# A change to a kernel

A Trainium2 kernel in Tile. Each change is traced through the code before it is run; then its result is given, and at the end why.

## The inputs

From the reference program:

~~~python
D_MODEL = 2048
BATCH = 1
SEQ = 256
DEPTH = 2
GRID_W = 64
N_BRANCH = 4
BRANCH_W = D_MODEL // N_BRANCH
SHORT_CONV = 3
HEAD_DIM = 64
N_Q_HEADS = BRANCH_W // HEAD_DIM
N_KV_HEADS = 2
KV_W = N_KV_HEADS * HEAD_DIM
Q_BLOCK = 128
ROPE_THETA = 10000.0
RWKV_N = 64
RWKV_H = BRANCH_W // RWKV_N
DECAY_LORA = 96
ICLR_LORA = 96
LONG_CONV = 31
RMS_EPS = 1e-6
GN_EPS = 64e-5
LN_EPS = 1e-5
SPLIT_SIZES = (
    BRANCH_W, BRANCH_W, BRANCH_W, BRANCH_W,
    BRANCH_W, KV_W, KV_W, BRANCH_W,
    BRANCH_W, BRANCH_W, BRANCH_W, BRANCH_W,
    BRANCH_W, BRANCH_W, BRANCH_W,
    N_BRANCH * D_MODEL,
)
P_IN = 13 * BRANCH_W + 2 * KV_W + N_BRANCH * D_MODEL
kernel_name = "bidir_parallel_hybrid_conv_gqa_rwkv7_conformer"
_first_inputs = setup_inputs
_narrow_inputs = setup_inputs
~~~

The reference program's inputs, by name, type and shape:

~~~text
x: float32 [1, 256, 2048]
norm_g: float32 [2, 2048]
w_in: float32 [2, 2048, 15104]
b_gate: float32 [2, 4, 2048]
conv_a_w: float32 [2, 3, 512]
q_norm_g: float32 [2, 64]
k_norm_g: float32 [2, 64]
w0: float32 [2, 2, 512]
w_lora_a: float32 [2, 2, 2048, 96]
w_lora_b: float32 [2, 2, 96, 512]
a0: float32 [2, 2, 512]
a_lora_a: float32 [2, 2, 2048, 96]
a_lora_b: float32 [2, 2, 96, 512]
mu_rkv: float32 [2, 2, 3, 512]
k_k: float32 [2, 512]
k_a: float32 [2, 512]
r_k: float32 [2, 8, 64]
gn_g: float32 [2, 512]
gn_b: float32 [2, 512]
dw_w: float32 [2, 31, 512]
dw_b: float32 [2, 512]
ln_g: float32 [2, 512]
ln_b: float32 [2, 512]
w_branch: float32 [2, 4, 512, 2048]
w_out: float32 [2, 2048, 2048]
final_norm_g: float32 [2048]
~~~

## The kernel

This version passes the check below. Parts that the changes do not touch are left out, as marked.

~~~python
import math
from contextlib import ExitStack, contextmanager
import numpy as np
import concourse.bass as bass
import concourse.tile as tile
from concourse import mybir
from concourse._compat import with_exitstack
F32 = mybir.dt.float32
F32R = mybir.dt.float32r
AF = mybir.ActivationFunctionType
ALU = mybir.AluOpType
AX = mybir.AxisListType
PSUM = bass.MemoryType.PSUM
DRAM = bass.MemoryType.DRAM
P = 128
D = 2048
S = 256
DEPTH = 2
W = 512
KT = D // P
NT = W // P
CH = 64
NCH = S // CH
LORA = 96
DECAY = math.exp(-0.5)
PAR = {}
# ... lines 27 to 32 left out
NPAR = _n
CST = {}
# ... lines 35 to 40 left out
NCST = _n
NKEEP = CST["bdones"]
C_A, C_B, C_C, C_D = 0, 2048, 2048 + 1280, 2048 + 1280 + 2048
C_G = 13 * W + 256
# ... lines 45 to 52 left out
    def hp(base, i):
        return [base + i * 64 + j for j in range(64)] + [base + (i + 4) * 64 + j for j in range(64)]
# ... lines 55 to 68 left out
TILES = tile_order()
SP, DVE, ACT = mybir.EngineType.SP, mybir.EngineType.DVE, mybir.EngineType.Activation
BR_ORDER = (0, 1, 3, 2)
def stream_order():
    t = lambda *names: [("B",) + x[:2] for n in names for x in TILES if x[0] in n]
    m = lambda br: [("M", br, g) for g in range(8)]
    return ([("L", j, 0) for j in range(3)] + t(("c_k", "c_r", "c_v"), ("k", "v"),
                                                ("q", "b_z", "a_cg", "a_x", "a_bg", "a_z"), ("d_gate", "d_val"))
            + [x for y in zip(m(0), m(1)) for x in y] + t(("d_z",)) + m(3) + t(("c_z",)) + m(2) + [("O", 0, g) for g in range(8)])
STREAM = stream_order()
NCHUNK = sum({"L": 2, "B": 2, "M": 5, "O": 4}[x[0]] for x in STREAM)
class Arena:
    U = 32
    def __init__(self, ap, words):
        self.ap, self.n = ap, words // self.U
        self.when = np.zeros(self.n)
        self.used = np.zeros(self.n, bool)
        self.live = {}
        self.peak = 0
    def get(self, words, keep=False, take=True, now=0.0):
        m = -(-words // self.U)
        best = None
# ... lines 91 to 115 left out
    def free(self):
        return int((~self.used).sum()) * self.U
    def put(self, j, m, when):
        self.used[j:j + m] = False
        self.when[j:j + m] = when
class Side:
    def __init__(self, gen, at, lead):
        self.gen, self.at, self.lead, self.alive = gen, at, lead, True
        self.due = self.want = self.net = 0
        self.purse = self
class Engine:
    def __init__(self, k, name):
        self.k, self.name, self.real = k, name, getattr(k.tc.nc, name)
# ... lines 129 to 163 left out
    def __init__(self, k):
        for n in ("tensor", "vector", "scalar", "gpsimd", "sync"):
            setattr(self, n, Engine(k, n))
class Kern:
    AHEAD = 3
    FAR = 1
    INFL = 1.05
    RAW = 9
    BUSY = 1.2
    SLACK = 0.4
    OVER = 1.5
    MM = -1.0
    RUN = 1056
    MC = -0.7
    PM = -1.5
    LN = -3.6
    LEAD = 1.7
    TWAIT = 24.0
    XSTEP = 1.0
    PARTS = 1
    LATE = 3.0
    LEAD_A = 2.0
    LEAD_B = 1.8
    LEAD_D = 1.0
    TAP = 1.0
    DMA = 2.5
    SLABS = 9
    ARENA = (32 + 474 + 32 + 8 - 8 + 16 - 64 + 128 + 16 + 6 - 88 - 16 - 8 - 16 - 32 * FAR - 32 * PARTS - 16) * 32
    def __init__(self, ctx, tc, io):
        self.tc, self.io = tc, io
        self.now = self.due = self.landed = 0.0
        self.clk = {"vector": 0.0, "scalar": 0.0}
        self.ring = [0.0] * 4
        self.rushing = False
        self.next = dict(self.clk)
        self.nc = Clocked(self)
        pool = lambda name, space=None: ctx.enter_context(
            tc.tile_pool(name=name, bufs=1, space=space) if space else tc.tile_pool(name=name, bufs=1))
        self.cst = pool("cst")
        self.wp = pool("wp")
# ... lines 204 to 208 left out
        self.cur = None
        self.arena = Arena(self.cst.tile([P, self.ARENA], F32, name="arena"), self.ARENA)
    def a(self, shape, keep=False):
        words = int(np.prod(shape[1:]))
        if self.cur is None:
            t = self.now
            while not self.arena.get(words, keep, False) and self.now < t + 50:
                self.now += 0.2
                self.pump()
        j, m = self.arena.get(words, keep, now=self.now)
        purse = self.cur.purse if self.cur else None
        if purse:
            purse.net += m * Arena.U
        ap = self.arena.ap[:, j * Arena.U:j * Arena.U + words]
        if len(shape) > 2:
            names = "abcd"[:len(shape) - 1]
            ap = ap.rearrange(f"p ({' '.join(names)}) -> p {' '.join(names)}",
                              **{k: v for k, v in zip(names, shape[1:])})
        self.arena.live[id(ap)] = (ap, m, purse, j)
        return ap
    def room(self, words):
        e = self.cur
        e.want, e.net = 0, 0
        while (self.arena.free() < words + 640 + sum(max(0, x.want - x.net) for x in self.side)
               or not self.arena.get(min(words, self.RUN), take=False)):
            yield 0.4
        e.want = words
    def f(self, *aps):
        for ap in aps:
            _, m, purse, j = self.arena.live.pop(id(ap))
            self.arena.put(j, m, max(self.now, self.due, self.landed + 3.0, *self.clk.values()) + self.OVER)
            if purse:
                purse.net -= m * Arena.U
    def slab(self, shape, dt=F32):
        self.n += 1
        return self.sp.tile(shape, dt, tag="slab", bufs=self.SLABS, name=f"slab_{self.n}")
    def scratch(self, shape):
        self.n += 1
        return self.dr.tile(shape, F32, name=f"scratch_{self.n}")
    def a1(self):
        return self.a([P, S])
    def psum(self, tag, bufs):
        self.n += 1
        return self.ps.tile([P, 512], F32, tag=tag, bufs=bufs, name=f"{tag}_{self.n}")
    def pside(self):
        self.ring = self.ring[1:] + [self.now + 1.5]
        return self.psum("sd", 4)
    def add(self, gen, lead=None):
        e = Side(gen, self.now, lead or self.LEAD)
        if self.cur:
            e.purse = self.cur.purse
        self.side.append(e)
        return e
    @contextmanager
    def rush(self):
        self.rushing = True
        with self.tc.high_priority():
            yield
        self.rushing = False
    def step(self, e):
        self.due = max(self.now, e.due)
        self.landed = 0.0
        self.cur = e
        c = next(e.gen, None)
        self.cur = None
        e.due = max(self.due, self.landed)
        if c is None:
            e.alive = False
            self.side.remove(e)
        else:
            e.at = self.now + c if c > 0 else e.due - c if c < 0 else e.due + self.SLACK
    def pump(self):
        for e in list(self.side):
            if e.at <= self.now and max(self.clk.values()) - self.now < e.lead and self.ring[-3] <= self.now:
                self.step(e)
    def drain(self, e):
        t = self.now
        e.lead = max(e.lead, self.LATE)
        while e.alive:
            if self.now > t + 300:
                raise RuntimeError(f"{e.gen.__name__} is stuck: {self.arena.free()} words free, "
                                   f"{[(x.gen.__name__, x.want, x.net, x.at) for x in self.side]}")
            self.now += 0.2
            self.pump()
    def consts(self):
        nc = self.nc
        self.c = self.cst.tile([P, NKEEP], F32, name="consts")
# ... lines 296 to 301 left out
        for l in range(DEPTH):
            t = self.cst.tile([P, NPAR], F32, name=f"par{l}")
            self.par.append(t)
        e = self.cst.tile([P, 4], F32, name="eps")
        for i, v in enumerate((1e-6, 64e-5, 1e-5)):
            nc.gpsimd.memset(e[:, i:i + 1], v)
        self.e_rms, self.e_gn, self.e_ln = (e[:, i:i + 1] for i in range(3))
        def zeros(name, shape):
            t = self.cst.tile(shape, F32, name=name)
            nc.gpsimd.memset(t, 0.0)
            return t
# ... lines 313 to 317 left out
        self.rd = self.cst.tile([P, NT, NCH, CH], F32, name="rd")
    def pc(self, name, i=0):
        o = PAR[name] + i
        return self.par[self.l][:, o:o + 1]
    def stream(self):
        for l in range(DEPTH):
            for j in range(NCHUNK):
                yield self.io["w"][l, j]
    def wtile(self, tag, bufs, dt=F32):
        self.n += 1
        return self.wp.tile([P, 1024], dt, tag=tag, bufs=bufs, name=f"{tag}_{self.n}")
    def load(self):
        src = next(self.src, None)
        if src is None:
            return False
        raw = self.wtile("raw", 3 + self.FAR)
        with self.tc.high_priority():
            self.nc.sync.dma_start(raw, src)
        self.raws.append(raw)
        return True
# ... lines 338 to 343 left out
        raw = self.raws.pop(0)
        hi = self.wtile("hi", 3, F32R)
# ... lines 346 to 351 left out
    def low(self, w):
        if w[1] is None:
            w[1] = self.wtile("lo", 2, F32R)
            with self.tc.high_priority():
                self.nc.vector.tensor_tensor(w[1], w[2], w[0].bitcast(F32), ALU.subtract)
    def chunk(self):
        while len(self.ready) < self.AHEAD and self.fetch():
            pass
        w = self.ready.pop(0)
        self.low(w)
        if self.ready:
            self.low(self.ready[0])
        return w[:2]
    def passes(self, o, w, xs, first, last):
        nc = self.nc
        hi, lo = w
        for i, (c, x) in enumerate(xs):
            nc.tensor.matmul(o, hi[:, c * P:(c + 1) * P], x[:, 0, :], start=first and i == 0, stop=False)
            nc.tensor.matmul(o, hi[:, c * P:(c + 1) * P], x[:, 1, :], start=False, stop=False)
            self.pump()
        for i, (c, x) in enumerate(xs):
            nc.tensor.matmul(o, lo[:, c * P:(c + 1) * P], x[:, 0, :], start=False, stop=last and i == len(xs) - 1)
            self.pump()
    def wide(self, o, w, xs, first, last):
        nc = self.nc
        hi, lo = w
        for i, (c, x) in enumerate(xs):
            nc.tensor.matmul(o, hi[:, c * P:(c + 1) * P], x, start=first and i == 0, stop=False)
            self.pump()
        for i, (c, x) in enumerate(xs):
            nc.tensor.matmul(o[:, 0], lo[:, c * P:(c + 1) * P], x[:, 0, :], start=False, stop=last and i == len(xs) - 1)
            self.pump()
    def tile_b(self, src):
        self.tiles += 1
        o = self.psum(*(("mb", 1) if self.tiles == 4 else ("mg", 3))).rearrange("p (a t) -> p a t", a=2)
        for j in range(2):
            w = self.chunk()
            self.wide(o, w, [(k % 8, src[k // 4][:, k % 4]) for k in range(j * 8, j * 8 + 8)], j == 0, j == 1)
        return o
    def tile_branch(self, y):
        ps = self.psum("mb", 1)
        w = self.chunk()
        for j in range(2):
            self.passes(ps[:, j * S:(j + 1) * S], w, [(j * NT + k, y[:, k]) for k in range(NT)], True, True)
        return ps.rearrange("p (j t) -> p j t", j=2)
    def whole(self, out, ps):
        nc = self.nc
        with self.tc.high_priority():
            nc.scalar.activation(out, ps[:, 1], AF.Copy)
            nc.vector.tensor_tensor(out, ps[:, 0], out, ALU.add)
        return out
    def operand(self):
        return self.slab([P, 4, 2, S], F32R)
    def split(self, hi, lo, src, scale=1.0):
        nc = self.nc
        nc.scalar.activation(hi, src, AF.Copy, scale=scale)
        nc.vector.scalar_tensor_tensor(lo, src, scale, hi.bitcast(F32), ALU.mult, ALU.subtract)
    def new_rstd(self, sums):
        self.rbc = self.a([P, S], True)
        self.rsqrt(sums, 1.0 / D, self.e_rms, self.rbc)
    def first_x(self):
        nc = self.nc
        self.l = 0
        self.rstd = None
        self.xT = [self.operand() for _ in range(4)]
        self.xs = [self.a([P, 4, S], True) for _ in range(4)]
        with self.tc.high_priority(), self.tc.manual_schedule(engines={SP, ACT, DVE}):
            nc.scalar.dma_start(self.par[0], self.io["par"][0])
            nc.scalar.preload_act_table_set("natural_log")
            raw, hi, lo = self.wtile("raw", 3 + self.FAR), self.wtile("hi", 3, F32R), self.wtile("lo", 2, F32R)
# ... lines 422 to 459 left out
            self.f(sq)
    def late_rstd(self, sq):
        yield 5.0
        sums = self.pside()[:, :S]
        self.nc.tensor.matmul(sums, self.ones, sq[:, 0], start=True, stop=True)
        self.new_rstd(sums)
        self.f(sq)
# ... lines 467 to 475 left out
                    nc.vector.scalar_tensor_tensor(t[:, i], x[:, j + i], self.pc("norm_g", self.hk + i), self.rbc,
                                                   ALU.mult, ALU.mult)
# ... lines 478 to 484 left out
    def evac(self, out, ps):
        self.whole(out, ps)
        if self.raw and self.rstd:
            self.drain(self.rstd)
        if self.raw:
            self.nc.vector.tensor_tensor(out, out, self.rbc, ALU.mult)
    def silu2(self, z):
        nc = self.nc
        s, y = self.a([P, S], True), self.a1()
        self.whole(y, z)
        nc.scalar.activation(s, y, AF.Tanh, scale=0.5)
        nc.vector.scalar_tensor_tensor(s, s, 1.0, y, ALU.add, ALU.mult)
        self.f(y)
        return s
    def finish(self, ys, i, y):
        self.split(ys[:, i, 0, :], ys[:, i, 1, :], y)
    def rsqrt(self, ps, scale, eps, out, made=None):
        nc = self.nc
        def after(i, prev, kind):
            self.tc.add_manual_dep(i.ins, prev.ins.name, mybir.DependencyInfo(kind, mybir.DependencyReason.DATA),
                                   reason="tables")
            return i
        sync, order = mybir.DependencyClass.Sync, mybir.DependencyClass.NoSync
        with self.tc.high_priority():
            if made:
                i = after(nc.scalar.preload_act_table_set("natural_log"), made, sync)
            ln = nc.scalar.activation(out, ps, AF.Ln, scale=scale, bias=eps)
            if made:
                after(ln, i, order)
            i = after(nc.scalar.preload_act_table_set("exp_and_others"), ln, order)
            after(nc.scalar.activation(out, out, AF.Exp, scale=-0.5), i, order)
    def branch_a(self, ys, i, u, bg, z):
        nc = self.nc
        yield from self.room(256)
# ... lines 519 to 524 left out
        yield 0.9
        nc.vector.tensor_tensor(y, y, bg, ALU.mult)
        nc.vector.tensor_tensor(y, y, z, ALU.mult)
        self.finish(ys, i, y)
        self.f(bg, z, y)
        yield 1.1
    def parts(self, x):
        self.n += 1
        n = int(np.prod(x.shape[1:]))
        t = self.wp.tile([P, 2, 512], F32R, tag="part", bufs=self.PARTS, name=f"part_{self.n}")
        hi, lo = t[:, 0, :n], t[:, 1, :n]
        view = lambda a: a.rearrange("p (a t) -> p a t", a=x.shape[1]) if len(x.shape) > 2 else a
        self.nc.scalar.activation(view(hi), x, AF.Copy)
        self.nc.vector.tensor_tensor(view(lo), x, view(hi).bitcast(F32), ALU.subtract)
        return hi, lo
    def exact(self, ps, stationary, parts):
        hi, lo = parts
        self.nc.tensor.matmul(ps, stationary, hi, start=True, stop=False)
        return self.nc.tensor.matmul(ps, stationary, lo, start=False, stop=True)
    def head_rstd(self, x):
        nc = self.nc
        out = self.a1()
        nc.scalar.activation(out, x, AF.Square)
        parts = self.parts(out)
        yield self.PM
        ps = self.pside()[:, :S]
        self.rsqrt(ps, 1.0 / 64, self.e_rms, out, self.exact(ps, self.bdr, parts))
        yield 0
        return out
    def norm_rope(self, x, rs, g, dst):
        nc = self.nc
        xn = self.a1()
        nc.vector.scalar_tensor_tensor(xn, x, g, rs, ALU.mult, ALU.mult)
        t = self.a1()
        nc.vector.tensor_tensor(t, xn, self.cos, ALU.mult)
        parts = self.parts(xn)
        yield self.PM
        ps = self.pside()
        self.exact(ps[:, :S], self.permr, parts)
        nc.vector.tensor_tensor(xn, ps[:, :S], self.sin, ALU.mult)
        for sl, d in dst:
            nc.vector.tensor_tensor(d, t[sl], xn[sl], ALU.add)
        self.f(t, xn)
        yield self.MM
    def branch_b(self, k, v, qz):
        nc = self.nc
        lo, hi = slice(0, 64), slice(64, 128)
        rs = yield from self.head_rstd(k)
        kz = self.kz
# ... lines 574 to 581 left out
        for i in range(NT):
            while len(qz) <= i:
                yield 0.5
            q, bz = qz[i]
            if i == 0:
                ys = self.ys[1] = self.operand()
            yield from self.room(2900)
            rs = yield from self.head_rstd(q)
            qr = self.a1()
            yield from self.norm_rope(q, rs, self.pc("qg"), [(slice(0, P), qr)])
            self.f(q, rs)
            pt = self.a([P, 2, 2, S])
            pes = []
# ... lines 595 to 634 left out
        self.f(vt)
    def conv_d(self, acc, i, u):
        nc = self.nc
        w = lambda j: self.pc("dw_w", j * NT + i)
        a = acc[:, i]
        nc.vector.tensor_scalar(a, u[:, 0:S], w(0), self.dwb2[:, i:i + 1], ALU.mult, ALU.add)
        for j in range(1, 31):
            nc.vector.scalar_tensor_tensor(a, u[:, j:j + S], w(j), a, ALU.mult, ALU.add)
            yield self.TAP
        self.f(u)
    def branch_d(self, acc, convs, dz):
        nc = self.nc
        for i in range(NT):
            while len(convs) <= i:
                yield 0.5
            yield from convs[i]
        while self.merged < 1:
            yield 0.5
        ys = self.ys[3] = self.operand()
        yield 0
        sq = self.a([P, NT, S])
        nc.vector.tensor_tensor(sq[:, 0:2], acc[:, 0:2], acc[:, 2:4], ALU.add)
        nc.vector.tensor_tensor(sq[:, 0], sq[:, 0], sq[:, 1], ALU.add)
        yield self.LN
        ps = self.pside()
        nc.tensor.matmul(ps[:, :S], self.ones, sq[:, 0], start=True, stop=True)
        for i in range(NT):
            nc.vector.scalar_tensor_tensor(acc[:, i], ps[:, :S], -1.0 / W, acc[:, i], ALU.mult, ALU.add)
            nc.scalar.activation(sq[:, i], acc[:, i], AF.Square)
        nc.vector.tensor_tensor(sq[:, 0:2], sq[:, 0:2], sq[:, 2:4], ALU.add)
        nc.vector.tensor_tensor(sq[:, 0], sq[:, 0], sq[:, 1], ALU.add)
        yield self.MM
        ps = self.pside()
        made = nc.tensor.matmul(ps[:, :S], self.ones, sq[:, 0], start=True, stop=True)
        self.f(sq)
        rs = self.a1()
        self.rsqrt(ps[:, :S], 0.25 / W, self.e_ln, rs, made)
        yield 0
        for i in range(NT):
            while len(dz) <= i:
                yield 0.5
            x = self.a1()
            nc.vector.scalar_tensor_tensor(x, acc[:, i], 0.5, rs, ALU.mult, ALU.mult)
            nc.scalar.activation(x, x, AF.Identity, scale=self.pc("ln_g", i), bias=self.pc("ln_b", i))
            t = self.a1()
            nc.scalar.activation(t, x, AF.Tanh, scale=0.5)
            yield 0
            nc.vector.scalar_tensor_tensor(x, t, 1.0, x, ALU.add, ALU.mult)
# ... lines 683 to 688 left out
    def rwkv(self, rkv, tl, cz):
        nc = self.nc
        lo, hi = slice(0, 64), slice(64, 128)
# ... lines 692 to 694 left out
        for d in range(2):
            kb = self.slab([P, NT, NCH, 2, CH])
            rd = self.rd
            dend = self.a([P, NT, NCH], True)
            gs = self.slab([P, NT, NCH, P])
            av2 = self.slab([P, 2, NT, S])
            al, vv = av2[:, 0], av2[:, 1]
            scr = self.scratch([P, NT * NCH, CH])
            flip = lambda x: x[:, ::-1] if d else x
            for p0 in range(0, NT, 2):
                pp = slice(p0, p0 + 2)
                v5 = lambda x: x.rearrange("p a (c t) -> p a c t", c=NCH)
                while self.cv < p0 + 1:
                    yield 0.5
                yield from self.room(3300)
                lbs = []
                for i in range(2):
                    lb = self.a([P, 2, P])
                    nc.gpsimd.dma_start(lb[:LORA], self.io["lorab"][l, d, :, :, (p0 + i) * P:(p0 + i + 1) * P])
                    lbs.append(lb)
                yield 0.3
                r2, k2 = self.a([P, 2, S]), self.a([P, 2, S])
                v2 = vv[:, pp]
                for i in range(2):
                    df = self.a([P, 3, S])
                    for j in range(3):
                        u = rkv[j][:, p0 + i]
                        prv = u[:, S + 1:1:-1] if d else u[:, 0:S]
                        nc.scalar.activation(df[:, j], prv, AF.Copy, scale=self.pc("mu", (d * 3 + j) * NT + p0 + i))
                    yield 0
# ... lines 725 to 733 left out
                for i in range(2):
                    nc.scalar.activation(rs[:, i], k2[:, i], AF.Square, scale=self.pc("k_k", p0 + i))
                yield 0
                for i in range(2):
                    p, lb = p0 + i, lbs[i]
                    ps = self.pside()
                    for j in range(2):
                        nc.tensor.matmul(ps[:, j * S:(j + 1) * S], lb[:LORA, j], tl[j][d][:LORA], start=True, stop=True)
                    self.f(lb)
                    nc.scalar.activation(flip(sg[:, i]), ps[:, :S], AF.Tanh, scale=0.5, bias=self.w0h[:, d * NT + p:d * NT + p + 1])
                    nc.scalar.activation(flip(ai[:, i]), ps[:, S:], AF.Tanh, scale=0.5, bias=self.a0h[:, d * NT + p:d * NT + p + 1])
                    yield 0.8
                parts = self.parts(rs)
                yield self.PM
                ps = self.pside()
                self.exact(ps, self.bdr, parts)
                made = nc.vector.tensor_scalar(rs, ps.rearrange("p (a t) -> p a t", a=2), 1e-24, None, ALU.max)
                self.rsqrt(rs, 1.0, 0.0, rs, made)
                yield 0.8
                nc.vector.tensor_scalar(sg, sg, 0.5, 0.5, ALU.mult, ALU.add)
                for i in range(2):
                    nc.vector.tensor_tensor_scan(sg[:, i], self.scan, sg[:, i], 0.0, ALU.mult, ALU.add)
                pi = self.a([P, 2, NCH, CH + 1])
                nc.vector.memset(pi[:, :, :, 0:1], 1.0)
                nc.scalar.activation(pi[:, :, :, 1:], v5(sg), AF.Exp, scale=-DECAY)
                pv = sg
                nc.scalar.activation(pv, sg, AF.Exp, scale=DECAY)
                yield 1.0
                for i in range(2):
                    nc.vector.scalar_tensor_tensor(rs[:, i], k2[:, i], self.pc("k_k", p0 + i), rs[:, i], ALU.mult, ALU.mult)
                yield 0.6
                nc.vector.scalar_tensor_tensor(v5(al[:, pp]), v5(rs), -1.0, pi[:, :, :, :CH], ALU.mult, ALU.mult)
                nc.vector.scalar_tensor_tensor(rs, ai, 1.0, rs, ALU.add, ALU.mult)
                yield 1.0
# ... lines 768 to 776 left out
                yield 1.0
                nc.vector.tensor_tensor(rd[:, pp], v5(r2), pi[:, :, :, 1:], ALU.mult)
                for i in range(2):
                    nc.vector.scalar_tensor_tensor(r2[:, i], r2[:, i], self.pc("r_k", p0 + i), ai[:, i], ALU.mult, ALU.mult)
                self.f(ai)
                yield 1.0
                nc.scalar.activation(dend[:, pp], pi[:, :, :, CH], AF.Copy)
                self.f(pi)
                yield 0
                parts = self.parts(r2)
                yield self.PM
                ps = self.pside()
                self.exact(ps, self.bdr, parts)
                ps2 = ps.rearrange("p (a t) -> p a t", a=2)
                if d == 0:
                    nc.vector.tensor_tensor(ysum[:, pp], ps2, v2, ALU.mult)
                else:
                    nc.vector.tensor_tensor(r2, ps2, v2, ALU.mult)
                    nc.vector.tensor_tensor(ysum[:, pp], ysum[:, pp], r2[:, :, ::-1], ALU.add)
                self.f(r2)
                for p in (p0, p0 + 1):
# ... lines 798 to 806 left out
                    nc.vector.tensor_tensor(gs[:, p, :, 0:CH], ps4[:, :, 0:CH],
                                            self.mlow[:, None, :].to_broadcast([P, NCH, CH]), ALU.mult)
                    nc.scalar.activation(gs[:, p, :, CH:], ps4[:, :, CH:], AF.Copy)
                    nc.gpsimd.dma_start(scr[:, p * NCH:(p + 1) * NCH], gs[:, p, :, CH:])
                    yield 0.8
            self.f(tl[0][d], tl[1][d])
            if d == 1:
                self.f(*rkv)
            self.cur.want = 0
            yield 4.0
            yield from self.room(2400)
            mb = self.a([P, 32, 32])
            for h in range(2):
                for b in range(2):
                    q0, r0 = (h * 2 + b) * 16, h * 64 + b * 32
                    nc.gpsimd.dma_start(mb[q0:q0 + 16], scr[r0:r0 + 32, :, b * 32:b * 32 + 32].rearrange("r n c -> n r c"))
            xi = self.a([P, 32, 32])
# ... lines 824 to 836 left out
            nc.vector.tensor_copy(xt[:64], xi[:64].rearrange("p r c -> p c r"))
            scr2 = self.scratch([2, 64, 32, 32])
            nc.gpsimd.dma_start(scr2[0], xi[:64])
            nc.gpsimd.dma_start(scr2[1], xt[:64])
            self.f(xi, xt)
            self.cur.want = 0
            yield from self.room(4300)
            bd = self.bd
            ready = []
            self.add(self.inverses(bd, gs, scr2, ready))
            out = []
            pre = self.add(self.chunks(0, out, bd, al, vv, kb, gs, rd))
            for p in range(NT):
# ... lines 850 to 856 left out
                for half in range(2):
# ... lines 858 to 865 left out
                    def mm2(lhs, rhs, c0=0):
                        ps = self.pside()
                        for c in range(c0, 2):
                            a, b = cols[c]
                            self.blocks(ps[:, a:b], lhs(c), rhs[:, a:b], True, True)
                        return ps
# ... lines 872 to 886 left out
                    for c in range(2):
# ... lines 888 to 902 left out
                        if b - a == P:
                            ps = self.pside()
                            nc.tensor.transpose(ps[:, :P], bs, self.ident)
                            s0 = self.a([P, P])
                            with self.rush():
                                nc.scalar.activation(s0, ps[:, :P], AF.Copy, scale=dend[:, p, 2 * half + c:2 * half + c + 1])
                            yield 0
                    self.f(hs, ls)
                if p % 2 == 0:
                    continue
                sq = self.a([P, 2, S])
                nc.scalar.activation(sq, y2, AF.Square)
                parts = self.parts(sq)
                yield self.PM
                ps = self.pside()
                made = self.exact(ps, self.bdr, parts)
                self.rsqrt(ps.rearrange("p (a t) -> p a t", a=2), 1.0 / 64, self.e_gn, sq, made)
                yield 0
                nc.vector.tensor_tensor(y2, y2, sq, ALU.mult)
                self.f(sq)
                yield 0.6
                for i in range(2):
                    nc.vector.scalar_tensor_tensor(ysum[:, p - 1 + i], flip(y2[:, i]), self.pc("gn_g", p - 1 + i),
                                                   ysum[:, p - 1 + i], ALU.mult, ALU.add)
                self.f(y2)
# ... lines 928 to 932 left out
        ys = self.operand()
# ... lines 934 to 941 left out
        self.ys[2] = ys
    def blocks(self, o, w, x, start, stop):
        self.nc.tensor.matmul(o, w, x, start=start, stop=stop)
    def inverses(self, bd, gs, scr, ready):
        nc = self.nc
        xt = bd["X"][0]
        for h in range(2):
            q0 = h * 32 + 16
            nc.gpsimd.dma_start(xt[h * 64 + 32:h * 64 + 64], scr[1, q0:q0 + 16].rearrange("n r c -> r n c"))
        for h in range(2):
            for b in range(2):
                q0, r0 = (h * 2 + b) * 16, h * 64 + b * 32
                nc.gpsimd.dma_start(bd["T"][0][r0:r0 + 32, :, r0:r0 + 32], scr[0, q0:q0 + 16].rearrange("n r c -> r n c"))
        yield self.TWAIT
        t = bd["T"][0]
        n = NT * NCH
        w1 = self.a([P, n, 32])
        ps = self.pside().rearrange("p (c n) -> p c n", c=n)
        for c in range(n):
            for h in range(2):
                hs = slice(h * 64, h * 64 + 64)
                nc.tensor.matmul(ps[h * 64:h * 64 + 32, c], gs[hs, c // NCH, c % NCH, CH:CH + 32], xt[hs, c], start=True, stop=True)
        for h in range(2):
            nc.scalar.activation(w1[h * 64:h * 64 + 32], ps[h * 64:h * 64 + 32], AF.Copy)
        yield self.MC
        ps = self.pside().rearrange("p (c n) -> p c n", c=n)
        for c in range(n):
            for h in range(2):
                ks = slice(h * 64, h * 64 + 32)
                nc.tensor.matmul(ps[h * 64:h * 64 + 32, c], w1[ks, c], t[ks, c, h * 64:h * 64 + 32], start=True, stop=True)
        self.f(w1)
        for h in range(2):
            nc.scalar.activation(t[h * 64 + 32:h * 64 + 64, :, h * 64:h * 64 + 32], ps[h * 64:h * 64 + 32], AF.Copy)
        yield self.MC
        ready.extend(range(NT))
        yield 0
    def chunks(self, n, out, bd, al, vv, kb, gs, rd):
        nc = self.nc
        lo, hi = slice(0, 64), slice(64, 128)
# ... lines 981 to 1005 left out
        nc.tensor.transpose(ps4[:, 3], al[:, p, ts], self.ident)
        for h, (dst, cols) in enumerate(((lo, slice(0, CH)), (hi, slice(CH, P)))):
            for j, src in enumerate((hi, lo)):
                nc.scalar.activation(ex[dst, j, :, CH:], ps4[src, 0:2, cols], AF.Copy)
            for c, src in enumerate((lo, hi)):
                nc.scalar.activation(ex[dst, 2:4, c, cols], ps4[src, 2:4, cols], AF.Copy)
            if h == 0:
                yield 0.6
        out.append((ex, mk, w))
        yield self.PM
    def layer(self, l):
        nc, io = self.nc, self.io
        self.l = l
        par = lambda n, w: self.par[l][:, PAR[n]:PAR[n] + w]
        self.n += 1
        dv = self.cst.tile([P, 24 + 8 + 8 + 4 + 4 + 4], F32, name=f"derived{l}")
        self.omu, self.w0h, self.a0h, self.kah, self.dwb2, self.gnb2 = (
            dv[:, a:b] for a, b in ((0, 24), (24, 32), (32, 40), (40, 44), (44, 48), (48, 52)))
        bg = self.cst.tile([P, 4 * KT], F32, name=f"b_gate{l}")
        nc.vector.tensor_scalar(bg, par("b_gate", 4 * KT), 0.5, None, ALU.mult)
        self.bgh, self.fng = bg, par("fng", KT)
        nc.vector.tensor_scalar(self.omu, par("mu", 24), -1.0, 1.0, ALU.mult, ALU.add)
        for o, n, w, f in ((self.w0h, "w0", 8, 0.5), (self.a0h, "a0", 8, 0.5), (self.kah, "k_a", 4, 0.5),
                           (self.dwb2, "dw_b", 4, 2.0), (self.gnb2, "gn_b", 4, 2.0)):
            nc.vector.tensor_scalar(o, par(n, w), f, None, ALU.mult)
        lt = [self.a([P, S], True) for _ in range(4)]
        tl = [[lt[0], lt[1]], [lt[3], lt[2]]]
        rkv = [self.a([P, NT, S + 2], True) for _ in range(3)]
        for u in rkv:
            nc.vector.memset(u[:, :, 0:1], 0.0)
            nc.vector.memset(u[:, :, S + 1:S + 2], 0.0)
        if l == 0:
            t = self.a([P, 2, P])
            nc.sync.dma_start(t, io["cst"][:, NKEEP:].rearrange("p (a n) -> p a n", a=2))
            rounded = self.cst.tile([P, 2, P], F32R, name="rounded")
            nc.scalar.activation(rounded, t, AF.Copy)
            self.f(t)
            self.bdr, self.permr = rounded[:, 0], rounded[:, 1]
        self.ys = [None] * 4
        self.merged = 0
        got = {}
        gens = [[] for _ in range(4)]
        acc = [None] * 8
        mT = []
        self.raw, self.hk = True, 0
        h = [self.operand() for _ in range(4)]
        norm = self.add(self.normalise(h))
        for n, (kind, a, i) in enumerate(STREAM):
            if n == self.RAW:
                self.drain(norm)
                self.f(self.rbc)
                self.raw, self.xT = False, h
            if kind == "L":
                ps = self.tile_b(self.xT)
                self.evac(lt[a], ps)
                nc.gpsimd.dma_start(lt[3][a * (P - LORA):(a + 1) * (P - LORA)], lt[a][LORA:])
                if a < 2:
                    nc.scalar.activation(lt[a][:LORA], lt[a][:LORA], AF.Tanh)
            elif kind == "B":
                self.tile_in(a, i, self.tile_b(self.xT), got, gens, rkv, tl)
            elif kind == "M":
                self.merge(l, a, i, acc, mT, gens[a])
                self.merged += i == 7
        self.project(l, mT)
# ... lines 1070 to 1118 left out
    def merge(self, l, br, g, acc, mT, gens):
        nc = self.nc
        first, last = br == BR_ORDER[0], br == BR_ORDER[-1]
        z = self.a([P, 2, S])
        for j in range(2):
            o = br * KT + 2 * g + j
            self.whole(z[:, j], self.tile_b(self.xT))
            nc.scalar.activation(z[:, j], z[:, j], AF.Tanh, scale=0.5, bias=self.bgh[:, o:o + 1])
        for e in gens:
            self.drain(e)
        psb = self.tile_branch(self.ys[br])
        if first:
            acc[g] = self.a([P, 2, S], True)
        with self.tc.high_priority():
            nc.vector.scalar_tensor_tensor(acc[g] if first else z, z, 1.0, psb, ALU.add, ALU.mult)
        if not first:
            nc.vector.tensor_tensor(acc[g], acc[g], z, ALU.add)
        self.f(z)
        if last:
            if g % 2 == 0:
                mT.append(self.operand())
            m, j = mT[-1], g % 2 * 2
            with self.tc.high_priority():
                self.split(m[:, j:j + 2, 0, :], m[:, j:j + 2, 1, :], acc[g], 0.25)
            self.f(acc[g])
    def project(self, l, mT):
        nc, io = self.nc, self.io
        last = l == DEPTH - 1
        src = io["xT"] if l == 0 else self.x1
        if not last:
            self.x1 = self.dr.tile([P, KT, S], F32, name=f"x{l}")
            self.l = l + 1
        xT, xs, sq = [], [], None
        for g in range(8):
            kk = slice(2 * g, 2 * g + 2)
# ... lines 1154 to 1167 left out
            elif not last:
                for j in range(2):
                    ps = self.tile_b(mT)
                    for i in range(2):
                        nc.vector.tensor_tensor(xr[:, j], ps[:, i], xr[:, j], ALU.add)
                nc.scalar.activation(s, xr, AF.Square)
                nc.vector.tensor_tensor(sq, sq, s, ALU.add)
                nc.vector.tensor_tensor(sq[:, 0], sq[:, 0], sq[:, 1], ALU.add)
                self.tc.keep_in_program_order(nc.scalar.preload_act_table_set("natural_log"))
                self.f(s)
                self.rstd = self.add(self.late_rstd(sq), 99.0)
            else:
                nc.vector.tensor_tensor(sq[:, 0], sq[:, 0], sq[:, 1], ALU.add)
                self.tc.keep_in_program_order(nc.scalar.preload_act_table_set("sqrt_and_others"))
                sums = self.pside()[:, :S]
                for j in range(2):
                    ps = self.tile_b(mT)
                    for i in (1, 0):
                        nc.vector.tensor_tensor(xr[:, j], ps[:, i], xr[:, j], ALU.add)
                    nc.scalar.activation(s[:, j], xr[:, j], AF.Square)
                    if j == 0:
                        nc.tensor.matmul(sums, self.ones, sq[:, 0], start=True, stop=False)
                for j in range(2):
                    nc.tensor.matmul(sums, self.ones, s[:, j], start=False, stop=j == 1)
                self.f(s)
            xs.append(xr)
            if last:
                for j in range(2):
                    nc.scalar.activation(xr[:, j], xr[:, j], AF.Copy, scale=self.fng[:, 2 * g + j:2 * g + j + 1])
                continue
            nc.sync.dma_start(self.x1[:, kk], xr)
            if g % 2 == 0:
                xT.append(self.operand())
            for j in range(2):
                k = 2 * g + j
                self.split(xT[-1][:, k % 4, 0, :], xT[-1][:, k % 4, 1, :], xr[:, j], self.pc("norm_g", k))
        self.xT, self.xs = xT, xs
        if not last:
            return
        self.rbc = self.a([P, S], True)
        nc.scalar.activation(self.rbc, sums, AF.Sqrt, scale=1.0 / D, bias=self.e_rms)
        nc.vector.reciprocal(self.rbc, self.rbc)
        self.f(sq)
        for g in range(8):
            n = 2 if g < 7 else 1
            for j in range(0, 2, n):
                k = slice(j, j + n)
                nc.vector.tensor_tensor(xs[g][:, k], xs[g][:, k], self.rbc[:, None, :].to_broadcast([P, n, S]), ALU.mult)
                (nc.sync if (g + j) % 2 else nc.scalar).dma_start(io["out"][:, 2 * g + j:2 * g + j + n], xs[g][:, k])
    def run(self):
        self.src = self.stream()
        self.ready, self.raws = [], []
        self.tiles = 0
        self.consts()
        self.first_x()
        with self.tc.manual_schedule(engines={mybir.EngineType.PE}):
            for l in range(DEPTH):
                self.layer(l)
@with_exitstack
def build(ctx: ExitStack, tc: tile.TileContext, io):
    Kern(ctx, tc, io).run()
def constants():
    c = np.zeros((P, NCST), np.float32)
    def put(name, a):
        c[:, CST[name]:CST[name] + a.shape[1]] = a
# ... lines 1233 to 1259 left out
def pack(inp):
# ... lines 1261 to 1263 left out
    def put(l, name, a):
        a = a.reshape(-1, P)
        par[l, :, PAR[name]:PAR[name] + a.shape[0]] = a.T
# ... lines 1267 to 1281 left out
    def tiles(mat):
        n = mat.shape[1] // P
        return mat.reshape(2, 8, P, n, P).transpose(3, 0, 2, 1, 4).reshape(2 * n, P, 1024)
    for l in range(DEPTH):
        n = 0
        wl, al = f["w_lora_a"][l], f["a_lora_a"][l]
        R = P - LORA
# ... lines 1289 to 1318 left out
def kernel(**inputs):
# ... lines 1320 to 1324 left out
    io = {k: nc.dram_tensor(k, v.shape, mybir.dt.from_np(v.dtype), kind="ExternalInput").ap() for k, v in arrays.items()}
    io["out"] = nc.dram_tensor("out_0_dram", (P, KT, S), F32, kind="ExternalOutput").ap()
# ... lines 1327 to 1332 left out
~~~

## The check

Each version is built for the chip and then run in the instruction-level simulator with its race detector on. The run must end, and the outputs must be finite and agree with the reference within bounds. A version can fail by a data race, a semaphore race, a deadlock, NaN or inf, wrong values, a read of memory that it has not written, or a refusal by the build. The simulator fills memory that was never written with NaN and refuses most reads of bytes that still belong to an earlier tile. Tile gives a tile its slot at its first write; tiles of one tag take their slots in the order in which the code first writes them, while other ready work may be reordered; a deadlock over slots is found when the kernel is built.

## Change 1, to the kernel above

~~~diff
--- before.py
+++ after.py
@@ -1,5 +1,5 @@
 import math
-from contextlib import ExitStack, contextmanager
+from contextlib import ExitStack, contextmanager, nullcontext
 import numpy as np
 import concourse.bass as bass
 import concourse.tile as tile
@@ -176,6 +176,7 @@
     RUN = 1056
     MC = -0.7
     PM = -1.5
+    HP = -2.5
     LN = -3.6
     LEAD = 1.7
     TWAIT = 24.0
@@ -184,7 +185,7 @@
     LATE = 3.0
     LEAD_A = 2.0
     LEAD_B = 1.8
-    LEAD_D = 1.0
+    LEAD_D = 1.4
     TAP = 1.0
     DMA = 2.5
     SLABS = 9
@@ -546,7 +547,7 @@
         out = self.a1()
         nc.scalar.activation(out, x, AF.Square)
         parts = self.parts(out)
-        yield self.PM
+        yield 2 * self.HP
         ps = self.pside()[:, :S]
         self.rsqrt(ps, 1.0 / 64, self.e_rms, out, self.exact(ps, self.bdr, parts))
         yield 0
@@ -558,7 +559,7 @@
         t = self.a1()
         nc.vector.tensor_tensor(t, xn, self.cos, ALU.mult)
         parts = self.parts(xn)
-        yield self.PM
+        yield self.HP
         ps = self.pside()
         self.exact(ps[:, :S], self.permr, parts)
         nc.vector.tensor_tensor(xn, ps[:, :S], self.sin, ALU.mult)
@@ -585,7 +586,7 @@
             q, bz = qz[i]
             if i == 0:
                 ys = self.ys[1] = self.operand()
-            yield from self.room(2900)
+            yield from self.room(2400)
             rs = yield from self.head_rstd(q)
             qr = self.a1()
             yield from self.norm_rope(q, rs, self.pc("qg"), [(slice(0, P), qr)])
@@ -648,27 +649,30 @@
             while len(convs) <= i:
                 yield 0.5
             yield from convs[i]
-        while self.merged < 1:
+        while not self.lull:
             yield 0.5
-        ys = self.ys[3] = self.operand()
-        yield 0
-        sq = self.a([P, NT, S])
+        yield from self.room(800)
+        sq = self.a([P, 2, S])
         nc.vector.tensor_tensor(sq[:, 0:2], acc[:, 0:2], acc[:, 2:4], ALU.add)
         nc.vector.tensor_tensor(sq[:, 0], sq[:, 0], sq[:, 1], ALU.add)
-        yield self.LN
+        yield 2 * self.LN
         ps = self.pside()
         nc.tensor.matmul(ps[:, :S], self.ones, sq[:, 0], start=True, stop=True)
         for i in range(NT):
             nc.vector.scalar_tensor_tensor(acc[:, i], ps[:, :S], -1.0 / W, acc[:, i], ALU.mult, ALU.add)
-            nc.scalar.activation(sq[:, i], acc[:, i], AF.Square)
-        nc.vector.tensor_tensor(sq[:, 0:2], sq[:, 0:2], sq[:, 2:4], ALU.add)
-        nc.vector.tensor_tensor(sq[:, 0], sq[:, 0], sq[:, 1], ALU.add)
-        yield self.MM
+            nc.scalar.activation(sq[:, int(i > 0)], acc[:, i], AF.Square)
+            if i:
+                nc.vector.tensor_tensor(sq[:, 0], sq[:, 0], sq[:, 1], ALU.add)
+        yield self.LN
         ps = self.pside()
         made = nc.tensor.matmul(ps[:, :S], self.ones, sq[:, 0], start=True, stop=True)
         self.f(sq)
         rs = self.a1()
         self.rsqrt(ps[:, :S], 0.25 / W, self.e_ln, rs, made)
+        while self.merged < 1:
+            yield 0.5
+        ys = self.ys[3] = self.operand()
+        self.cur.want = 0
         yield 0
         for i in range(NT):
             while len(dz) <= i:
@@ -706,10 +710,11 @@
                 v5 = lambda x: x.rearrange("p a (c t) -> p a c t", c=NCH)
                 while self.cv < p0 + 1:
                     yield 0.5
-                yield from self.room(3300)
+                yield from self.room(3136)
+                buf = self.a([P, 2 * NCH * (CH + 1)])
                 lbs = []
                 for i in range(2):
-                    lb = self.a([P, 2, P])
+                    lb = buf[:, i * 2 * P:(i + 1) * 2 * P].rearrange("p (j n) -> p j n", j=2)
                     nc.gpsimd.dma_start(lb[:LORA], self.io["lorab"][l, d, :, :, (p0 + i) * P:(p0 + i + 1) * P])
                     lbs.append(lb)
                 yield 0.3
@@ -739,7 +744,6 @@
                     ps = self.pside()
                     for j in range(2):
                         nc.tensor.matmul(ps[:, j * S:(j + 1) * S], lb[:LORA, j], tl[j][d][:LORA], start=True, stop=True)
-                    self.f(lb)
                     nc.scalar.activation(flip(sg[:, i]), ps[:, :S], AF.Tanh, scale=0.5, bias=self.w0h[:, d * NT + p:d * NT + p + 1])
                     nc.scalar.activation(flip(ai[:, i]), ps[:, S:], AF.Tanh, scale=0.5, bias=self.a0h[:, d * NT + p:d * NT + p + 1])
                     yield 0.8
@@ -753,7 +757,7 @@
                 nc.vector.tensor_scalar(sg, sg, 0.5, 0.5, ALU.mult, ALU.add)
                 for i in range(2):
                     nc.vector.tensor_tensor_scan(sg[:, i], self.scan, sg[:, i], 0.0, ALU.mult, ALU.add)
-                pi = self.a([P, 2, NCH, CH + 1])
+                pi = buf.rearrange("p (a c t) -> p a c t", a=2, c=NCH)
                 nc.vector.memset(pi[:, :, :, 0:1], 1.0)
                 nc.scalar.activation(pi[:, :, :, 1:], v5(sg), AF.Exp, scale=-DECAY)
                 pv = sg
@@ -781,7 +785,7 @@
                 self.f(ai)
                 yield 1.0
                 nc.scalar.activation(dend[:, pp], pi[:, :, :, CH], AF.Copy)
-                self.f(pi)
+                self.f(buf)
                 yield 0
                 parts = self.parts(r2)
                 yield self.PM
@@ -813,8 +817,9 @@
             if d == 1:
                 self.f(*rkv)
             self.cur.want = 0
+            self.lull = d == 1
             yield 4.0
-            yield from self.room(2400)
+            yield from self.room(2304)
             mb = self.a([P, 32, 32])
             for h in range(2):
                 for b in range(2):
@@ -840,7 +845,7 @@
             nc.gpsimd.dma_start(scr2[1], xt[:64])
             self.f(xi, xt)
             self.cur.want = 0
-            yield from self.room(4300)
+            yield from self.room(1500)
             bd = self.bd
             ready = []
             self.add(self.inverses(bd, gs, scr2, ready))
@@ -1012,7 +1017,7 @@
             if h == 0:
                 yield 0.6
         out.append((ex, mk, w))
-        yield self.PM
+        yield self.HP
     def layer(self, l):
         nc, io = self.nc, self.io
         self.l = l
@@ -1043,6 +1048,7 @@
             self.bdr, self.permr = rounded[:, 0], rounded[:, 1]
         self.ys = [None] * 4
         self.merged = 0
+        self.lull = False
         got = {}
         gens = [[] for _ in range(4)]
         acc = [None] * 8
@@ -1129,17 +1135,21 @@
         psb = self.tile_branch(self.ys[br])
         if first:
             acc[g] = self.a([P, 2, S], True)
-        with self.tc.high_priority():
-            nc.vector.scalar_tensor_tensor(acc[g] if first else z, z, 1.0, psb, ALU.add, ALU.mult)
-        if not first:
-            nc.vector.tensor_tensor(acc[g], acc[g], z, ALU.add)
+        if last and g % 2 == 0:
+            mT.append(self.operand())
+        n = 1 if last and g == 7 else 2
+        for j in range(0, 2, n):
+            k, o = slice(j, j + n), g % 2 * 2 + j
+            with self.tc.high_priority():
+                nc.vector.scalar_tensor_tensor((acc[g] if first else z)[:, k], z[:, k], 1.0, psb[:, k], ALU.add, ALU.mult)
+            with self.tc.high_priority() if n == 1 else nullcontext():
+                if not first:
+                    nc.vector.tensor_tensor(acc[g][:, k], acc[g][:, k], z[:, k], ALU.add)
+            if last:
+                with self.tc.high_priority():
+                    self.split(mT[-1][:, o:o + n, 0, :], mT[-1][:, o:o + n, 1, :], acc[g][:, k], 0.25)
         self.f(z)
         if last:
-            if g % 2 == 0:
-                mT.append(self.operand())
-            m, j = mT[-1], g % 2 * 2
-            with self.tc.high_priority():
-                self.split(m[:, j:j + 2, 0, :], m[:, j:j + 2, 1, :], acc[g], 0.25)
             self.f(acc[g])
     def project(self, l, mT):
         nc, io = self.nc, self.io
@@ -1173,12 +1183,10 @@
                 nc.scalar.activation(s, xr, AF.Square)
                 nc.vector.tensor_tensor(sq, sq, s, ALU.add)
                 nc.vector.tensor_tensor(sq[:, 0], sq[:, 0], sq[:, 1], ALU.add)
-                self.tc.keep_in_program_order(nc.scalar.preload_act_table_set("natural_log"))
                 self.f(s)
-                self.rstd = self.add(self.late_rstd(sq), 99.0)
             else:
                 nc.vector.tensor_tensor(sq[:, 0], sq[:, 0], sq[:, 1], ALU.add)
-                self.tc.keep_in_program_order(nc.scalar.preload_act_table_set("sqrt_and_others"))
+                self.tc.keep_in_program_order(nc.scalar.preload_act_table_set("natural_log"))
                 sums = self.pside()[:, :S]
                 for j in range(2):
                     ps = self.tile_b(mT)
@@ -1200,13 +1208,14 @@
                 xT.append(self.operand())
             for j in range(2):
                 k = 2 * g + j
-                self.split(xT[-1][:, k % 4, 0, :], xT[-1][:, k % 4, 1, :], xr[:, j], self.pc("norm_g", k))
+                with self.tc.high_priority():
+                    self.split(xT[-1][:, k % 4, 0, :], xT[-1][:, k % 4, 1, :], xr[:, j], self.pc("norm_g", k))
         self.xT, self.xs = xT, xs
         if not last:
+            self.tc.keep_in_program_order(nc.scalar.preload_act_table_set("natural_log"))
+            self.rstd = self.add(self.late_rstd(sq), 99.0)
             return
-        self.rbc = self.a([P, S], True)
-        nc.scalar.activation(self.rbc, sums, AF.Sqrt, scale=1.0 / D, bias=self.e_rms)
-        nc.vector.reciprocal(self.rbc, self.rbc)
+        self.new_rstd(sums)
         self.f(sq)
         for g in range(8):
             n = 2 if g < 7 else 1
~~~

### Trace

1. The diff, hunk by hunk.
 - Import of `nullcontext`, a new number `HP`, and `LEAD_D` 1.0 to 1.4.
 - `head_rstd`, `norm_rope` and the end of `chunks` yield other delays; `branch_b` asks `room(2400)`.
 - `branch_d`: gate `self.lull`, `room(800)`, `sq` cut from `[P, NT, S]` to `[P, 2, S]`, squares summed one by one, `ys[3]` (tag slab) requested later.
 - `rwkv`: one arena piece `buf` serves `lb` twice and then `pi`; rooms 3136, 2304, 1500; `lull` is set.
 - `layer` clears `lull`; `merge` splits its tail by `j`, halved only at the last `g`.
 - `project`: the table preload and `late_rstd` move to the end, the splits become high priority, and the final reciprocal root uses `new_rstd`.

2. Delays. `step` does `e.due - c if c < 0`, so `2 * self.HP` = -5.0 resumes 5.0 after `due`, and `2 * self.LN` resumes 7.2 after. These move only the place of issue; Tile still records each dependency. In `head_rstd` the part tile has `PARTS = 1`, so the next `parts` first writes a slot whose last readers are two PE matmuls of the earlier part. Could a longer delay let another generator call `parts` before those matmuls are in the program, with PE in manual order? That could already happen under `yield self.PM`: side X writes part 1 and yields, side Y writes part 2, which waits for X's matmuls. It would lock only if Y's matmuls preceded X's on PE. With 5.0 against `PM`'s 1.5, Y could overtake X more easily.

3. That suspicion needs the sides that overlap. Users of `parts` are `branch_b` (`head_rstd`, `norm_rope`) and `rwkv`. Suppose X yields -5.0 in `head_rstd`, and `rwkv` then runs `parts(rs)` with `yield self.PM`. The `due` of Y should include the estimated time its own writes land, and the conversion of Y follows X's release. Whether `Engine` accounts for the slot is in the left-out `call` lines. The printed lines therefore neither close nor prove an inversion. It would need `rwkv`'s preparation to fall in that 5.0 window; it stays a residual risk.

4. `branch_d` numerics. First use: `sq[:, 0:2]` = acc0+acc2, acc1+acc3; `sq[:, 0]` becomes the total; `ones` sums it over partitions. For i=0 the square goes to `sq[:, 0]`; could it overwrite the matmul's operand? The square reads `acc[:, 0]`, which was updated from `ps`, the result of that matmul, so it follows. For i=1,2,3, `int(i > 0)` is 1: the square goes to `sq[:, 1]`, then `sq0 += sq1`. The next square's overwrite of `sq[:, 1]` is a tracked write after read. After i=3, `sq0` holds all four. The second matmul reads exactly that, and the scale 0.25/W is unchanged.

5. The PSUM there: `pside` twice, tag `sd`, 4 banks; each tile is one start/stop group read by DVE or ACT, never by a pool engine. `rs` takes 256 words after `f(sq)` returned 512, inside the 800 asked for.

6. Gate `lull`. Who writes it first? `layer` writes False before the stream loop that adds `branch_d`; `rwkv` writes `d == 1` at the end of each direction's preparation. At d=0 it stays False, at d=1 it becomes True and nothing resets it until the next layer. `merge` for branch 3 drains `branch_d`; `drain` advances `now` and pumps every side, so `rwkv` keeps moving. `c_z` comes later in STREAM, after m(3). Is `cz` needed before `lull`? The printed preparation reads `rkv`, `tl` and `self.cv`, all loaded earlier; the printed d=0 recurrence shows no `cz`, though some of its lines are left out. The bound is 300 units of `now`.

7. Room cycle: `branch_d` holds `want` 800 while it waits for `merged < 1`. Its unspent claim is at most 800-256 = 544 after `rs`, added to `rwkv`'s need of 2304+640. `merged` rises from the main stream, which for branch 0 drains only its own gens, not `branch_d` or `rwkv`. Then `self.cur.want = 0` gives the claim back. Those lines show no circular wait between `branch_d` and `rwkv`.

8. Slabs. `ys[3]` is requested after `merged >= 1`, so `ys[0]` has had all its readers issued. A typical count: h 4, ys0, ys1, kb, gs, av2 = 9. `ys[3]` first writes after ys0's last matmul frees its slot. With `lull`, direction 1's three slabs are written before it, and they take direction 0's slots. In `merge`, `operand()` is called sooner, but its first write is still the split, after `tile_branch`; slot order is unchanged.

9. `buf`: 2*4*65 = 520 words, 17 units. `lb` views are 0..255 and 256..511, in bounds. `pi` is rearranged over all 520 with t=65. The `memset` and `Exp` over `pi` come after both LORA matmuls in the code and overlap their bytes in one arena tile, so Tile orders write after read. `pi[..., 0]` is memset and `1:` is written by `Exp`: every word is covered. `f(buf)` passes the object `a` registered; `lb` views are no longer freed separately.

10. Rooms 2400, 3136, 2304 and 1500: the preparation drops one 512-word pair. The drop from 4300 to 1500 ahead of `inverses` (w1 512) and `chunks` is larger. What `get` does when nothing fits and the sizes of `ex`, `mk` and `w` are left out, so the peak cannot be formed.

11. `merge` for g=0..6 has n=2, k=0:2, o=g%2*2: the same slices as before. For g=7, j=0 gives o=2 and j=1 gives o=3, with shapes `[P, 1, S]` throughout. Each add precedes its split, and `f(z)` and `f(acc[g])` follow. The `psb` operand is DVE's only PSUM input.

12. `project`, layer 0: between the old and new place of `self.add(self.late_rstd(sq), 99.0)` the printed code has a DMA, `operand` and splits, none of which calls `pump`; `now` is therefore the same, and `sq` is still live. `late_rstd` still exists before the next layer's `evac` drains it. The last layer: preload of natural_log, then Square, Copy, `Ln`, preload of exp, `Exp` with -0.5. The Trainium skill's activation page says a function missing from the active set gives garbage but that the compiler inserts the needed load; `Ln` is ordered before the exp preload by `after(..., ln, order)`. The result is (sum/D+eps)^-0.5, as the removed Sqrt and reciprocal gave. `rbc` is written whole before its readers.

13. Weighing: values and shapes hold in every changed line. The riskiest new access is `pi` overwriting the `lb` bytes, closed by the overlap tracked on the arena tile that holds `buf`. Residual risks are a slot inversion on `part` and arena exhaustion, both possible, neither shown. The forecast is a pass.

Verdict before the run: it passes the check (chance of passing: 77 in 100).

### Result

The version deadlocked.

~~~text
DeadlockException: Deadlock detected!
Tile part_182_1357 (needed by I-1358, InstActivation from kernel.py::161) is waiting for a slot of tag 'part' of pool 'wp' (bufs=1); all of that tag's slots are held by part_181_1349.
Tile hi_192_1425 (needed by I-1426, InstActivation from kernel.py::161) is waiting for a slot of tag 'hi' of pool 'wp' (bufs=3); all of that tag's slots are held by hi_175_1323, hi_184_1367, hi_188_1395.
Tile lo_193_1427 (needed by I-1428, InstTensorTensor from kernel.py::161) is waiting for a slot of tag 'lo' of pool 'wp' (bufs=2); all of that tag's slots are held by lo_185_1369, lo_189_1397.
Tile raw_199_1483 (needed by I-1484, InstDMACopy from kernel.py::161) is waiting for a slot of tag 'raw' of pool 'wp' (bufs=4); all of that tag's slots are held by raw_183_1365, raw_187_1393, raw_191_1423, raw_196_1461.
If the tiles on a line above must be live at the same time, raise bufs= for their tag or give some of them another tag.
  line 1336, in kernel: with _tile.TileContext(nc, schedule_with_timeline_sim=True) as tc:
~~~

## Trying a fix

Steps 2 and 3 found it: `part_181_1349` holds the only `part` slot while `part_182_1357` needs it for I-1358. The numbers 181 and 182 leave no `pside` between the two. The `hi`, `lo` and `raw` lines are likely the stall behind it.

~~~diff
--- before.py
+++ after.py
@@ -178,4 +178,5 @@
     PM = -1.5
     HP = -2.5
+    held = None
     LN = -3.6
     LEAD = 1.7
@@ -530,4 +531,7 @@
         self.f(bg, z, y)
         yield 1.1
+    def turn(self):
+        while self.held is not None:
+            yield 0.2
     def parts(self, x):
         self.n += 1
@@ -538,7 +542,10 @@
         self.nc.scalar.activation(view(hi), x, AF.Copy)
         self.nc.vector.tensor_tensor(view(lo), x, view(hi).bitcast(F32), ALU.subtract)
+        self.held = hi
         return hi, lo
     def exact(self, ps, stationary, parts):
         hi, lo = parts
+        if self.held is hi:
+            self.held = None
         self.nc.tensor.matmul(ps, stationary, hi, start=True, stop=False)
         return self.nc.tensor.matmul(ps, stationary, lo, start=False, stop=True)
@@ -547,4 +554,5 @@
         out = self.a1()
         nc.scalar.activation(out, x, AF.Square)
+        yield from self.turn()
         parts = self.parts(out)
         yield 2 * self.HP
@@ -559,4 +567,5 @@
         t = self.a1()
         nc.vector.tensor_tensor(t, xn, self.cos, ALU.mult)
+        yield from self.turn()
         parts = self.parts(xn)
         yield self.HP
@@ -748,4 +757,5 @@
                     nc.scalar.activation(flip(ai[:, i]), ps[:, S:], AF.Tanh, scale=0.5, bias=self.a0h[:, d * NT + p:d * NT + p + 1])
                     yield 0.8
+                yield from self.turn()
                 parts = self.parts(rs)
                 yield self.PM
@@ -788,4 +798,5 @@
                 self.f(buf)
                 yield 0
+                yield from self.turn()
                 parts = self.parts(r2)
                 yield self.PM
@@ -918,4 +929,5 @@
                 sq = self.a([P, 2, S])
                 nc.scalar.activation(sq, y2, AF.Square)
+                yield from self.turn()
                 parts = self.parts(sq)
                 yield self.PM
~~~

Each printed caller now starts a part only after `exact` has issued both matmuls of the previous one, so the order on PE agrees with the order of the single slot, whatever the delays. No tile or space is added. The waits shift later issues, and a left-out user of `parts` without `exact` would leave `held` set. The smaller `room` claims could still expose arena exhaustion. A pass is more likely than not. Chance of passing: 72 in 100.

The patched version passed the check.

The check's pass bears out the ordering cause and shows no second fault such as arena exhaustion; the patched version was not run on a chip. The patch cures the fault and keeps the new delays, but a side waiting in `turn` issues its later work later. "Steps 2 and 3 found it" says too much: step 3 left it open ("neither close nor prove an inversion"). No run tested the five `turn` calls singly.

## Why change 1 failed

The rule comes from `PARTS = 1`, the manual order of PE and the yield between `parts` and `exact`: the side that writes the slot first must also issue its matmuls first.

Before the change every printed yield there was `PM`, so similar delays usually kept that order. That was timing, not a lock. The delays of 5.0 and 2.5 in `branch_b`, beside 1.5 in `rwkv`, made overtaking easier; which sides met is only probable.

On a chip. The build stops while the instructions are being ordered, so no program exists and nothing reaches a chip.

The trace in hindsight. Step 2 reached the mechanism ("Y could overtake X more easily"), but step 3 let it go. It leaned on a time estimate in the left-out `call` lines, while the printed `pump` tests only `e.at`, the engine clocks against `e.lead`, and `ring`. Nothing printed excludes a second `parts` in the gap.

The overlap that step 3 called for was also likely from the printed order. `STREAM` puts `c_k, c_r, c_v` straight before `k, v` and `q`, so `rwkv` preparation and `branch_b` can probably run together, with delays of 1.5, 2.5 and 5.0 over one slot; the lines that add the two sides are left out. Step 3 was also too narrow in asking for `rwkv`'s preparation alone: `parts(sq)`, after the recurrence, uses the same slot. Those facts made a deadlock the leading forecast, though not its exact instructions.

Step 12 says `now` is the same because nothing between the two places pumps. The engine calls go through `Engine`, whose body is partly left out, so that was not established. Step 13 ranked the arena bytes as the riskiest access, above this slot.

To carry over. When generators share the slots of one tag, write a tile before a yield and issue its releasing instructions after it, on an engine kept in program order, look for what keeps a side that waits for a slot from issuing its own reads ahead of those that free the slot. A lock does so, and a slot for each side removes the wait; similar delays do neither.
